# A change to a kernel

A Trainium2 kernel in Tile for eight cores. Each change is traced through the code before it is run; then its result is given, and at the end why.

## The inputs

From the reference program:

~~~python
D_MODEL = 1024
BATCH = 1
SEQ = 1024
DEPTH = 2
HEAD_DIM = 64
MIX_WIDTH = 1024
A_HEADS = 4
A_KV_HEADS = 2
B_HEADS = 4
B_QK_DIM = 32
B_V_DIM = 64
C_HEADS = 4
C_Q_LORA = 256
C_KV_LORA = 128
C_NOPE = 64
C_ROPE = 32
C_V_DIM = 64
D_HEADS = 4
DILATED_CONFIGS = ((128, 1), (512, 4), (2048, 16))
D_FF = 2816
GRID_W = 64
Q_BLOCK = 128
ROPE_THETA = 10000.0
NORM_EPS = 1e-6
IN_SPLITS = (
    A_HEADS * HEAD_DIM, A_KV_HEADS * HEAD_DIM, A_KV_HEADS * HEAD_DIM,
    B_HEADS * 2 * B_QK_DIM, B_HEADS * 2 * B_QK_DIM, B_HEADS * B_V_DIM,
    C_Q_LORA, C_KV_LORA, C_ROPE,
    D_HEADS * HEAD_DIM, D_HEADS * HEAD_DIM, D_HEADS * HEAD_DIM,
)
IN_WIDTH = sum(IN_SPLITS)
kernel_name = 'hybrid_parallel_heads_encoder'
_drawn_inputs = setup_float32
def setup_float32(seed: int = 0) -> dict:
    key = jax.random.key(0)
    ks = jax.random.split(key, 26)
    f32 = jnp.float32
    def nrm(k, shape, fan_in):
        return jax.random.normal(k, shape, f32) * fan_in ** -0.5
    def gain(k, n):
        return 1.0 + 0.02 * jax.random.normal(k, (DEPTH, n), f32)
    return {
        'x': jax.random.normal(ks[0], (BATCH, SEQ, D_MODEL), f32),
        'norm1_g': gain(ks[1], D_MODEL),
        'w_in': nrm(ks[2], (DEPTH, D_MODEL, IN_WIDTH), D_MODEL),
        'a_qn_g': gain(ks[3], HEAD_DIM),
        'a_kn_g': gain(ks[4], HEAD_DIM),
        'b_qn_g': gain(ks[5], B_QK_DIM),
        'b_kn_g': gain(ks[6], B_QK_DIM),
        'b_lam_q1': 0.1 * jax.random.normal(ks[7], (DEPTH, B_QK_DIM), f32),
        'b_lam_k1': 0.1 * jax.random.normal(ks[8], (DEPTH, B_QK_DIM), f32),
        'b_lam_q2': 0.1 * jax.random.normal(ks[9], (DEPTH, B_QK_DIM), f32),
        'b_lam_k2': 0.1 * jax.random.normal(ks[10], (DEPTH, B_QK_DIM), f32),
        'b_sub_g': gain(ks[11], B_V_DIM),
        'c_qa_g': gain(ks[12], C_Q_LORA),
        'c_kva_g': gain(ks[13], C_KV_LORA),
        'c_wqb': nrm(ks[14], (DEPTH, C_Q_LORA, C_HEADS * (C_NOPE + C_ROPE)), C_Q_LORA),
        'c_wkvb': nrm(ks[15], (DEPTH, C_KV_LORA, C_HEADS * (C_NOPE + C_V_DIM)), C_KV_LORA),
        'c_qn_g': gain(ks[16], C_NOPE + C_ROPE),
        'c_kn_g': gain(ks[17], C_NOPE + C_ROPE),
        'd_qn_g': gain(ks[18], HEAD_DIM),
        'd_kn_g': gain(ks[19], HEAD_DIM),
        'w_out': nrm(ks[20], (DEPTH, MIX_WIDTH, D_MODEL), MIX_WIDTH),
        'norm2_g': gain(ks[21], D_MODEL),
        'w_up': nrm(ks[22], (DEPTH, D_MODEL, 2 * D_FF), D_MODEL),
        'conv_w': nrm(ks[23], (DEPTH, 3, 2 * D_FF), 3),
        'conv_b': 0.02 * jax.random.normal(ks[24], (DEPTH, 2 * D_FF), f32),
        'w_down': nrm(ks[25], (DEPTH, D_FF, D_MODEL), D_FF),
    }
def setup_float32(seed=0):
    import zlib
    import numpy as np
    out = dict(_drawn_inputs(seed))
    spreads = {}
    factors = {'norm1_g': 2.96,
     'a_qn_g': 8.0,
     'a_kn_g': 8.0,
     'b_qn_g': 5.798,
     'b_kn_g': 5.506,
     'b_lam_k1': 2.882,
     'b_lam_q2': 5.293,
     'b_lam_k2': 8.0,
     'b_sub_g': 4.718,
     'c_qa_g': 8.0,
     'c_kva_g': 8.0,
     'c_qn_g': 8.0,
     'c_kn_g': 8.0,
     'd_qn_g': 8.0,
     'd_kn_g': 8.0,
     'norm2_g': 2.705,
     'conv_b': 2.761}
    for name, (base, spread) in spreads.items():
        noise = np.random.default_rng([zlib.crc32(name.encode()), seed]).standard_normal(out[name].shape)
        drawn = base * np.exp(spread * noise) if base else spread * noise
        out[name] = jnp.asarray(drawn.astype(out[name].dtype))
    for name, factor in factors.items():
        out[name] = (out[name] * factor).astype(out[name].dtype)
    return out
def setup_inputs():
    return {k: jnp.asarray(v).astype(jnp.bfloat16) for k, v in setup_float32(0).items()}
~~~

## The kernel

This version passes the check below. Parts that the changes do not touch are left out, as marked.

~~~python
import math
from contextlib import ExitStack
import numpy as np
import concourse.bass as bass
from concourse import mybir
F16 = mybir.dt.float16
F32 = mybir.dt.float32
BF = mybir.dt.bfloat16
AF = mybir.ActivationFunctionType
OP = mybir.AluOpType
AX = mybir.AxisListType
P = 128
EPS = 1e-6
GROUPS = [list(range(8))]
RING = 18
MASKED = 30000.0
def input_shard_spec():
    return {"x": (None, ("core_a", "core_b", "hbm"), None)}
def _tables():
    pos = np.arange(1024, dtype=np.float64)
    freq = 1.0 / (10000.0 ** (np.arange(0, 32, 2, dtype=np.float64) / 32))
    def cs(ang):
        c, s = np.cos(ang), np.sin(ang)
        return np.concatenate([c, c], -1), np.concatenate([-s, s], -1)
    cr, sr = cs((pos // 64)[:, None] * freq)
    cc, sc = cs((pos % 64)[:, None] * freq)
    cm, sm = cs(pos[:, None] * freq)
# ... lines 28 to 37 left out
def kernel(tc, ins, outs):
    nc = tc.nc
    with (
        tc.sbuf_pool(name="const", bufs=1) as cp,
        tc.sbuf_pool(name="ring", bufs=RING) as ring,
        tc.sbuf_pool(name="work", bufs=1) as wp,
    ):
        _body(tc, nc, ins, outs[0], cp, ring, wp)
def _body(tc, nc, ins, out, cp, ring, wp):
    V, S, G, T = nc.vector, nc.scalar, nc.gpsimd, nc.tensor
# ... lines 48 to 55 left out
    def big(name="big"):
        return bigpool[0].tile([P, 1024], F32, name=name, tag="big", bufs=2)
    def acc(name="acc"):
        return bigpool[0].tile([P, 512], F32, name=name, tag="sm", bufs=4)
    def small16(name="sm16"):
        return bigpool[0].tile([P, 8, 128], F16, name=name, tag="sm", bufs=4)
    def small32(name="sm32"):
        return bigpool[0].tile([P, 512], F32, name=name, tag="sm", bufs=4)
    def sqt(name="sq"):
        return wp.tile([P, 512], F32, name=name, tag="sq", bufs=2)
    def t2(name="t2"):
        return wp.tile([P, 1024], F16, name=name, tag="t2", bufs=5)
    def tiny(n, name="tiny"):
        return wp.tile([P, n], F32, name=name, tag="tiny%d" % n, bufs=4)
    def wview(name, l, c0, c1, k0, k1):
        return ins[name][l].rearrange("(k p) n -> p k n", p=P)[:, k0:k1, c0:c1]
    def nload(name, l):
        t = wp.tile([P, 1024], BF, name=name, tag="ng", bufs=2)
        nc.sync.dma_start(out=t[:], in_=ins[name][l].partition_broadcast(P))
        return t
    gr = {}
    def bload(name, n, eng=nc.sync):
        t = cp.tile([P, 2, n], BF, name="g_" + name)
        eng.dma_start(out=t[:], in_=ins[name][:, :].partition_broadcast(P))
        gr[name] = t
    PROJ = ([(0, 512)], [(512, 1024)], [(1024, 1280), (2208, 2464)], [(1280, 1696)], [(1696, 2208)])
    PAIRS = (0, 2, 6, 4)
    EARLY = RING - 4
    class Stream:
        def __init__(self):
            self.items, self.order, self.tiles, self.auto = [], [], {}, False
            self.issued, self.nring, self.used_ring, self.pos, self.limit = 0, 0, 0, 0, 0
        def issue(self):
# ... lines 89 to 91 left out
            if spill is None:
                t = ring.tile([P, 2048], BF, name="w", tag="w")
# ... lines 94 to 98 left out
            for o, n, k, src in fn:
                nc.sync.dma_start(out=t[:, o:o + n].rearrange("p (a b) -> p a b", a=k), in_=src)
        def pump(self, n=1000):
            while n > 0 and self.issued < self.limit:
                spill = self.items[self.order[self.issued]][1]
                if spill is None and self.nring - self.used_ring >= RING:
                    return
                self.issue()
                n -= 1
        def get(self):
            if self.pos and self.tiles[self.pos - 1][1]:
                self.used_ring += 1
            if self.auto:
                self.pump()
            while self.pos not in self.tiles:
                self.issue()
            t, _ = self.tiles[self.pos]
            self.pos += 1
            return t
    ws = Stream()
    marks = []
    def plan(l):
        mk = {}
        for cols in PROJ:
            for kh in range(2):
                parts = []
                width = sum(c1 - c0 for c0, c1 in cols)
                o = 0
                for c0, c1 in cols:
                    parts.append((o, 4 * (c1 - c0), 4, wview("w_in", l, c0, c1, 4 * kh, 4 * kh + 4)))
                    o += 4 * (c1 - c0)
                ws.items.append((parts, None))
        mk["in"] = len(ws.items)
        for k2 in PAIRS:
            ws.items.append(([(0, 2048, 2, wview("w_out", l, 0, 1024, k2, k2 + 2))], None))
        mk["out"] = len(ws.items)
        for it in range(11):
            for sd in range(2):
                c0 = 2816 * sd + 256 * it
                ws.items.append(([(0, 2048, 8, wview("w_up", l, c0, c0 + 256, 0, 8))], None))
        mk["up"] = len(ws.items)
        for j in range(11):
            parts = []
            u = 4 * j
            while u < 4 * j + 4:
                q, kk = u // 11, u % 11
                n = min(4 * j + 4 - u, 11 - kk)
                parts.append((512 * (u - 4 * j), 512 * n, 2 * n,
                              wview("w_down", l, 256 * q, 256 * q + 256, 2 * kk, 2 * kk + 2 * n)))
                u += n
            ws.items.append((parts, (lambda j=j: dslot(j)) if j < 10 else None))
        mk["down"] = len(ws.items)
        u0, u1 = mk["out"], mk["up"]
        ws.order += list(range(len(ws.order), u0 + EARLY)) + [u1, u1 + 1, u1 + 2] + list(range(u0 + EARLY, u1))
        mk["mixer"] = len(ws.order)
        ws.order += list(range(u1 + 3, mk["down"]))
        marks.append(mk)
    def dslot(j):
        e, i = [(eA, 0), (eB, 0), (eB, 1), (eCl, 0), (eCl, 1), (eD, 0), (eD, 1), (eC, 0), (eC, 1), (eC, 2)][j]
        return e[:].rearrange("p r f -> p (r f)")[:, 2048 * i:2048 * i + 2048].bitcast(BF)
    plan(0)
    plan(1)
    ws.limit = marks[0]["in"]
    x16 = wp.tile([P, 1024], BF, name="x16", tag="t2", bufs=5)
    nc.sync.dma_start(out=x16[:], in_=ins["x"][0])
    n1g = [None, None]
    n2g = [None, None]
    n1g[0] = nload("norm1_g", 0)
    ident = cp.tile([P, P], F16, name="ident")
    nc.sync.dma_start(out=ident[:], in_=id_d[:, :])
    ws.pump(2)
    bload("a_qn_g", 64)
    bload("a_kn_g", 64)
    rope = cp.tile([P, 192], F32, name="rope")
    nc.sync.dma_start(out=rope[:], in_=rope_d[bass.ds(pid_s, 1)].rearrange("a p n -> (a p) n"))
    ws.pump(1)
    bload("b_qn_g", 32)
    bload("b_kn_g", 32)
    ws.pump(1)
    bload("c_qa_g", 256)
    bload("c_kva_g", 128)
    ws.pump(1)
    bload("d_qn_g", 64)
    bload("d_kn_g", 64)
    ws.pump(1)
    bload("c_qn_g", 96)
    bload("c_kn_g", 96)
    ws.pump(1)
    for nm, n in (("b_lam_q1", 32), ("b_lam_k1", 32), ("b_lam_q2", 32), ("b_lam_k2", 32), ("b_sub_g", 64)):
        bload(nm, n)
    xf = cp.tile([P, 1024], F32, name="xf")
    G.tensor_copy(xf[:], x16[:])
    biasB = cp.tile([P, 1024], F16, name="biasB")
    biasD = cp.tile([P, 4, 1024], F16, name="biasD")
    identb = cp.tile([P, P], BF, name="identb")
    cwraw = cp.tile([88, 4, 128], BF, name="cwraw")
    def late_loads():
        j0 = (7 - pid_s) * 128
        nc.sync.dma_start(out=biasB[:], in_=bias_d[:, 0, bass.ds(j0, 1024)])
        nc.sync.dma_start(out=biasD[:], in_=bias_d[:, 1:5, bass.ds(j0, 1024)])
        nc.sync.dma_start(out=identb[:], in_=idb_d[:, :])
        for l in range(2):
            nc.sync.dma_start(out=cwraw[44 * l:44 * l + 44, 0:3, :], in_=ins["conv_w"][l].rearrange("t (c p) -> c t p", p=P))
            nc.sync.dma_start(out=cwraw[44 * l:44 * l + 44, 3, :], in_=ins["conv_b"][l].rearrange("(c p) -> c p", p=P))
    mA = cp.tile([P, 258], F16, name="mA")
    mB = cp.tile([P, 516], F16, name="mB")
    mC = cp.tile([P, 1284], F16, name="mC")
    mD = cp.tile([P, 516], F16, name="mD")
    eps = cp.tile([P, 1], F32, name="eps")
    V.memset(eps[:], EPS)
    warm = cp.tile([P, 512], F16, name="warm")
    V.memset(warm[:], 0.0)
    for m in (mA, mB, mC, mD):
        G.memset(m[:], 1.0)
    qpA = cp.tile([P, 2, 2, 128], F16, name="qpA")
    qpB = cp.tile([P, 4, 2, 128], F16, name="qpB")
    qpD = cp.tile([P, 2, 2, 128], F16, name="qpD")
    for m in (qpA, qpB, qpD):
        G.memset(m[:], 0.0)
    eA = cp.tile([P, 8, 258], F16, name="eA")
    eB = cp.tile([P, 8, 516], F16, name="eB")
    eC = cp.tile([P, 8, 772], F16, name="eC")
    eCl = cp.tile([P, 8, 512], F16, name="eCl")
    eD = cp.tile([P, 8, 516], F16, name="eD")
    hmine = cp.tile([P, 8, 2], F16, name="hmine")
    halo = cp.tile([P, 10, 16], F16, name="halo")
    G.memset(halo[:], 0.0)
    tabs = [None, None]
    C_a, S_a, C_m, S_m = rope[:, 0:64], rope[:, 64:128], rope[:, 128:160], rope[:, 160:192]
    def make_tables(l):
        d = {}
        TC = cp.tile([P, 6, 64], F32, name="TC%d" % l, tag="TC")
        TS = cp.tile([P, 6, 64], F32, name="TS%d" % l, tag="TS")
        for h0, h1, g, sc in ((0, 4, gr["a_qn_g"], -0.125), (4, 6, gr["a_kn_g"], 1.0)):
            nh = h1 - h0
            gs = cp.tile([P, 64], F32, name="gsA%d_%d" % (l, h0))
            G.tensor_scalar(gs[:], g[:, l, :], sc, None, OP.mult)
            G.tensor_tensor(TC[:, h0:h1, :], gs[:].unsqueeze(1).to_broadcast([P, nh, 64]),
                            C_a.unsqueeze(1).to_broadcast([P, nh, 64]), OP.mult)
            gsv = gs[:].rearrange("p (a x f) -> p a x f", a=2, x=2)
            sv = S_a.rearrange("p (a x f) -> p a x f", a=2, x=2)
            tv = TS[:].rearrange("p h (a x f) -> p h a x f", a=2, x=2)
            for xx in range(2):
                for aa in range(2):
                    G.tensor_tensor(tv[:, h0:h1, aa, xx, :], sv[:, aa, xx, :].unsqueeze(1).to_broadcast([P, nh, 16]),
                                    gsv[:, aa, 1 - xx, :].unsqueeze(1).to_broadcast([P, nh, 16]), OP.mult)
        d["TC"], d["TS"] = TC, TS
        gB = cp.tile([P, 8, 32], F32, name="gB%d" % l)
        gB0 = cp.tile([P, 32], F32, name="gB0%d" % l)
        G.tensor_tensor(gB0[:], gr["b_qn_g"][:, l, :], gr["b_kn_g"][:, l, :], OP.mult)
        for h in range(4):
            G.tensor_scalar(gB[:, 2 * h:2 * h + 2, :], gB0[:].unsqueeze(1).to_broadcast([P, 2, 32]),
                            -(32 ** -0.5) * 2.0 ** (h + 1), None, OP.mult)
        gD = cp.tile([P, 64], F32, name="gD%d" % l)
        G.tensor_tensor(gD[:], gr["d_qn_g"][:, l, :], gr["d_kn_g"][:, l, :], OP.mult)
        G.tensor_scalar(gD[:], gD[:], -0.125, None, OP.mult)
        gC = cp.tile([P, 96], F32, name="gC%d" % l)
        G.tensor_scalar(gC[:], gr["c_qn_g"][:, l, :], -(96 ** -0.5), None, OP.mult)
        gCk = cp.tile([P, 32], F32, name="gCk%d" % l)
        G.tensor_copy(gCk[:], gr["c_kn_g"][:, l, 64:96])
        for nm, gg in (("q", gC[:, 64:96]), ("k", gCk[:])):
            a = cp.tile([P, 32], F32, name="mC%s%d" % (nm, l))
            b = cp.tile([P, 32], F32, name="mS%s%d" % (nm, l))
            G.tensor_tensor(a[:], gg, C_m, OP.mult)
            G.tensor_tensor(b[:, 0:16], gg[:, 16:32], S_m[:, 0:16], OP.mult)
            G.tensor_tensor(b[:, 16:32], gg[:, 0:16], S_m[:, 16:32], OP.mult)
            d["mC" + nm], d["mS" + nm] = a, b
        gCn = cp.tile([P, 64], F32, name="gCn%d" % l)
        G.tensor_tensor(gCn[:], gC[:, 0:64], gr["c_kn_g"][:, l, 0:64], OP.mult)
        li = 0.8 - 0.6 * math.exp(-0.3 * l)
        gsub = cp.tile([P, 64], F32, name="gsub%d" % l)
        G.tensor_scalar(gsub[:], gr["b_sub_g"][:, l, :], 1.0 - li, None, OP.mult)
        lam2 = cp.tile([P, 2, 32], F32, name="lam2%d" % l)
        G.tensor_tensor(lam2[:, 0, :], gr["b_lam_q1"][:, l, :], gr["b_lam_k1"][:, l, :], OP.mult)
        G.tensor_tensor(lam2[:, 1, :], gr["b_lam_q2"][:, l, :], gr["b_lam_k2"][:, l, :], OP.mult)
        d.update(gB=gB, gD=gD, gCn=gCn, gsub=gsub, lam2=lam2, li=li)
        tabs[l] = d
    def lam_tables(l):
        if True:
            d = tabs[l]
            ls = cp.tile([P, 2], F32, name="ls%d" % l)
            V.reduce_sum(out=ls[:], in_=d["lam2"][:], axis=AX.X)
            S.activation(ls[:], ls[:], AF.Exp)
            lv = cp.tile([P, 2], F32, name="lv%d" % l)
            V.memset(lv[:], 1.0)
            V.scalar_tensor_tensor(lv[:, 1:2], ls[:, 1:2], -d["li"], ls[:, 0:1], OP.add, OP.subtract)
            d["lamv"] = lv
    cw = cp.tile([P, 4, 88], F32, name="cw")
    def conv_tables():
        ps = bigpool[0].tile([P, 4, 128], BF, name="cwT", tag="sm", bufs=4)
        for t in range(4):
            T.transpose(ps[:, t, 0:88], cwraw[:, t, :], identb[0:88, 0:88])
        V.tensor_copy(cw[:], ps[:, :, 0:88])
    I32 = mybir.dt.int32
    def rstd_of(ss, n, dim, name):
        def w(nm):
            return wp.tile([P, n], F32, name=name + nm, tag="rs%s%d" % (nm, n), bufs=3)
# ... lines 296 to 303 left out
    def pool_rstd(ss, n, dim, name):
        def w(nm):
            return wp.tile([P, n], F32, name=name + nm, tag="rs%s%d" % (nm, n), bufs=3)
        u, y, a_ = w("u"), w("y"), w("a")
        V.tensor_scalar(u[:], ss, 1.0 / dim, EPS, OP.mult, OP.add)
        V.tensor_scalar(y[:].bitcast(I32), u[:].bitcast(I32), -0.5, float(0x5F1FFFF9), OP.mult, OP.add)
        for c1, c2 in ((0.703952253 * 2.38924456, 0.703952253), (1.5, 0.5)):
            G.tensor_tensor(a_[:], y[:], y[:], OP.mult)
            G.tensor_tensor(a_[:], a_[:], u[:], OP.mult)
            G.tensor_scalar(a_[:], a_[:], -c2, c1, OP.mult, OP.add)
            G.tensor_tensor(y[:], a_[:], y[:], OP.mult)
        return y
    def act_rstd(ss, n, dim, name):
        u = wp.tile([P, n], F32, name=name + "s", tag="rs_s%d" % n, bufs=3)
        S.activation(u[:], ss, AF.Sqrt, bias=eps[:], scale=1.0 / dim)
        V.reciprocal(u[:], u[:])
        return u
    def act_table(func, after=None):
        t = tiny(1, "tab")
        S.activation(t[:], eps[:] if after is None else after, func, bias=eps[:], scale=0.0)
    def keep_warm(n):
        ps = acc("warm")
        for _ in range(n):
            T.matmul(ps[:], lhsT=warm[:, 0:128], rhs=warm[:], start=True, stop=True)
    def row_rstd(l):
        s1 = tiny(1, "s1")
        if l == 0:
            ss = tiny(2, "ss")
            sq = sqt("sqx")
            S.activation(sq[:], x16[:, 0:512], AF.Square, accum_out=ss[:, 0:1])
            sq = sqt("sqx")
            V.tensor_tensor_reduce(out=sq[:], in0=x16[:, 512:1024], in1=x16[:, 512:1024], scale=1.0, scalar=0.0, op0=OP.mult,
                                   op1=OP.add, accum_out=ss[:, 1:2])
            V.tensor_tensor(s1[:], ss[:, 0:1], ss[:, 1:2], OP.add)
        else:
            V.reduce_sum(out=s1[:], in_=ss4[0][:], axis=AX.X)
        return act_rstd(s1[:], 1, 1024, "rx")
    def transposes(dst_ps, src16, n, width=128):
        for i in range(n):
            T.transpose(dst_ps[0:width, i, :], src16[:, i * width:(i + 1) * width], ident[:])
    def norm1(l, lp):
        src = x16 if l == 0 else xf
        if l:
            keep_warm(12)
        else:
            act_table(AF.Sqrt)
        r = row_rstd(l)
        hts = [wp.tile([P, 8, 130], F16, name="hT%d" % i, tag="hT%d" % i, bufs=1) for i in range(2 - l)]
        hs = [t2("h_%d" % i) for i in range(2 - l)]
        h32 = []
        for hf in range(2):
            c = slice(512 * hf, 512 * hf + 512)
            if l == 0:
                h32.append(lp.tile([P, 512], F32, name="h32", tag="pp", bufs=3))
                V.scalar_tensor_tensor(h32[hf][:], src[:, c], r[:], n1g[l][:, c], OP.mult, OP.mult)
                S.activation(hs[0][:, c], h32[hf][:], AF.Copy)
            else:
                V.scalar_tensor_tensor(hs[0][:, c], src[:, c], r[:], n1g[l][:, c], OP.mult, OP.mult)
        for hf in range(2):
            c = slice(512 * hf, 512 * hf + 512)
            if l == 0:
                V.tensor_tensor(hs[1][:, c], h32[hf][:], hs[0][:, c], OP.subtract)
        for hf in range(2):
            for i in range(2 - l):
                ps = small16()
                for j in range(4):
                    T.transpose(ps[:, j, :], hs[i][:, (4 * hf + j) * 128:(4 * hf + j + 1) * 128], ident[:])
                if i or (l and hf):
                    V.tensor_copy(hts[i][:, 4 * hf:4 * hf + 4, 0:128], ps[:, 0:4, :])
                else:
                    S.activation(hts[i][:, 4 * hf:4 * hf + 4, 0:128], ps[:, 0:4, :], AF.Copy)
        return hts
    def hilo(src, n, l, name):
        hi = t2(name + "hi")
        S.activation(hi[:, 0:n], src, AF.Copy)
        if l:
            return [hi]
        lo = t2(name + "lo")
        G.tensor_tensor(lo[:, 0:n], src, hi[:, 0:n], OP.subtract)
        return [hi, lo]
    def qT_tile(n, name):
        return wp.tile([P, n, 128], F16, name=name, tag=name, bufs=1)
    ET = mybir.EngineType
    def layer(l):
        if l == 0:
            make_tables(0)
        d = tabs[l]
        ctx = ExitStack()
        pctx = ExitStack()
        lp = pctx.enter_context(tc.sbuf_pool(name="mixer", bufs=1, reuse_waits="tile"))
        bigpool[0] = pctx.enter_context(tc.psum_pool(name="bigp", bufs=1, reuse_waits="tile"))
        with tc.manual_schedule(engines={ET.PE, ET.DVE, ET.Activation, ET.SP}):
            mixer(l, d, lp)
        pctx.close()
        ffn(l, ctx)
        ctx.close()
    def mixer(l, d, lp):
        hT = norm1(l, lp)
        sends = [eA, eB, eD, eC] + ([eCl] if l == 0 else [])
        cctx = ExitStack()
        cc = cctx.enter_context(tc.collective(replica_groups=GROUPS, shared_outs=[e[:] for e in sends], sems=len(sends)))
        incs = {}
        def send(i, m):
            incs[i] = cc.remote_dma_broadcast_einops(sends[i][:], m, remote_sem=cc.sems[i], repeat="R p f -> S p R f")
        def recv(i):
            cc.wait_inc(cc.sems[i], incs[i], acquire=[sends[i][:]])
        def proj(ps, cols, parts):
            w2 = [ws.get(), ws.get()]
            n = len(parts) * 8
            wo, po = 0, 0
            left = 4
            for c0, c1 in cols:
                m = c1 - c0
                i = 0
                for k in range(8):
                    for h_ in parts:
                        T.matmul(ps[:, po:po + m], lhsT=h_[:, k, 0:128],
                                 rhs=w2[k // 4][:, wo + (k % 4) * m:wo + (k % 4 + 1) * m], start=i == 0, stop=i == n - 1)
                        i += 1
                        left -= 1
                        if left == 0:
                            left = 4
                            yield
                wo += 4 * m
                po += m
        def run(g):
            for _ in g:
                pass
        ws.auto = False
        ws.pump()
        pA = acc("pA")
        run(proj(pA, PROJ[0], hT))
        qkv = pA[:, 0:384].rearrange("p (h d) -> p h d", h=6)
        sqA = sqt("sqA")
        S.activation(sqA[:, 0:384], pA[:, 0:384], AF.Square)
        t1 = lp.tile([P, 6, 64], F32, name="t1", tag="f0", bufs=1)
        r2 = lp.tile([P, 6, 64], F32, name="r2", tag="f1", bufs=1)
        ssA = tiny(6, "ssA")
        V.tensor_tensor(t1[:], qkv, d["TC"][:], OP.mult)
        V.reduce_sum(out=ssA[:], in_=sqA[:, 0:384].rearrange("p (h d) -> p h d", h=6), axis=AX.X)
        uA = wp.tile([P, 6], F32, name="uA", tag="uA", bufs=2)
        S.activation(uA[:], ssA[:], AF.Sqrt, bias=eps[:], scale=1.0 / 64)
        pv = pA[:, 0:384].rearrange("p (h x f) -> p h x f", x=2, f=16)
        tv = d["TS"][:].rearrange("p h (a x f) -> p (h a) x f", a=2, x=2)
        rv = r2[:].rearrange("p h (a x f) -> p (h a) x f", a=2, x=2)
        for xx in range(2):
            V.tensor_tensor(rv[:, :, xx, :], pv[:, :, 1 - xx, :], tv[:, :, xx, :], OP.mult)
        V.reciprocal(uA[:], uA[:])
        V.tensor_tensor(t1[:], t1[:], r2[:], OP.add)
        S.activation(mA[:, 128:258].rearrange("p (h e) -> p h e", h=2)[:, :, 0:64],
                     pA[:, 384:512].rearrange("p (h d) -> p h d", h=2), AF.Copy)
        qk = t2("qkA")
        V.tensor_tensor(qk[:, 0:256].rearrange("p (g v d) -> p v g d", g=2, v=2),
                        t1[:, 0:4, :].rearrange("p (v g) d -> p v g d", v=2),
                        uA[:, 0:4].rearrange("p (v g) -> p v g", v=2).unsqueeze(3).to_broadcast([P, 2, 2, 64]), OP.mult)
        V.tensor_tensor(qk[:, 256:384].rearrange("p (h d) -> p h d", h=2), t1[:, 4:6, :],
                        uA[:, 4:6].unsqueeze(2).to_broadcast([P, 2, 64]), OP.mult)
        pB = acc("pB")
        run(proj(pB, PROJ[1], hT))
        ps = small16()
        for i in (2, 0, 1):
            T.transpose(ps[:, i, :], qk[:, i * 128:(i + 1) * 128], ident[:])
        S.activation(mA[:, 0:128], ps[:, 2, :], AF.Copy)
        send(0, mA[:, :])
        for v in range(2):
            V.tensor_copy(qpA[64 * v:64 * v + 64, v, :, :], ps[64 * v:64 * v + 64, 0:2, :])
        def qk_norm(ps_, nh, dh, nm, late):
            sq_ = sqt("sq" + nm)
            S.activation(sq_[:], ps_[:], AF.Square)
            ss_ = tiny(2 * nh, "ss" + nm)
            V.reduce_sum(out=ss_[:], in_=sq_[:].rearrange("p (h d) -> p h d", d=dh), axis=AX.X)
            r_ = (pool_rstd if late else act_rstd)(ss_[:], 2 * nh, dh, "r" + nm)
            return r_
        def qk_scale(ps_, r_, nh, dh, gq, nm, late):
            n_ = lp.tile([P, 256], F32, name="n" + nm, tag="f2", bufs=1)
            pv_ = ps_[:].rearrange("p (h d) -> p h d", d=dh)
            o16 = t2("qk" + nm)
            V.tensor_tensor(o16[:, 256:512].rearrange("p (h d) -> p h d", d=dh), pv_[:, nh:, :],
                            r_[:, nh:].unsqueeze(2).to_broadcast([P, nh, dh]), OP.mult)
            V.tensor_tensor(n_[:].rearrange("p (h d) -> p h d", d=dh), pv_[:, 0:nh, :],
                            r_[:, 0:nh].unsqueeze(2).to_broadcast([P, nh, dh]), OP.mult)
            (G if late else V).tensor_tensor(o16[:, 0:256].rearrange("p (h d) -> p h d", d=dh),
                                             n_[:].rearrange("p (h d) -> p h d", d=dh), gq, OP.mult)
            return o16
        def qk_T1(o16, ps2):
            for i in (2, 3, 0, 1):
                T.transpose(ps2[:, i, :], o16[:, i * 128:(i + 1) * 128], ident[:])
            return ps2
        def qk_T2(ps2, m):
            S.activation(m[:, 0:256].rearrange("p (a b) -> p a b", a=2), ps2[:, 2:4, :], AF.Copy)
        def qk_T3(ps2, dh, qp):
            for v in range(P // dh):
                V.tensor_copy(qp[dh * v:dh * v + dh, v, :, :], ps2[dh * v:dh * v + dh, 0:2, :])
        rB_ = qk_norm(pB, 8, 32, "B", False)
        act_table(AF.Exp)
        qkB = qk_scale(pB, rB_, 8, 32, d["gB"][:], "B", False)
        pV = acc("pV")
        run(proj(pV, PROJ[2], [hT[0]]))
        S.activation(mB[:, 256:516].rearrange("p (h e) -> p h e", h=4)[:, :, 0:64],
                     pV[:, 0:256].rearrange("p (h d) -> p h d", h=4), AF.Copy)
        S.activation(mD[:, 256:516].rearrange("p (h e) -> p h e", h=4)[:, :, 0:64],
                     pV[:, 256:512].rearrange("p (h d) -> p h d", h=4), AF.Copy)
        pC = acc("pC")
        run(proj(pC, PROJ[3], hT))
        psB = qk_T1(qkB, small16())
        qk_T2(psB, mB)
        send(1, mB[:, :])
        recv(0)
        def c_lat():
            st["ssc"] = ssc = tiny(4, "ssc")
            sq = sqt("sqc")
            for i, (a, b, sc) in enumerate(((0, 256, 1 / 16), (256, 384, 128 ** -0.5), (384, 416, 1.0))):
                S.activation(sq[:, a:b], pC[:, a:b], AF.Square, scale=sc, accum_out=ssc[:, i:i + 1])
            st["rl"] = pool_rstd(ssc[:, 0:2], 2, 1, "rl")
        cl = lp.tile([P, 416], F32, name="cl", tag="f3", bufs=1)
        def c_cl():
            rl = st["rl"]
            V.scalar_tensor_tensor(cl[:, 0:256], pC[:, 0:256], rl[:, 0:1], gr["c_qa_g"][:, l, :], OP.mult, OP.mult)
            V.scalar_tensor_tensor(cl[:, 256:384], pC[:, 256:384], rl[:, 1:2], gr["c_kva_g"][:, l, :], OP.mult, OP.mult)
            S.activation(cl[:, 384:416], pC[:, 384:416], AF.Copy)
            st["clp"] = hilo(cl[:, 0:384], 384, l, "cl")
        if l == 0:
            lam_tables(0)
        cwq = cp.tile([P, 2, 384], BF, name="cwq", tag="cwq")
        nc.sync.dma_start(out=cwq[:], in_=ins["c_wqb"][l].rearrange("(k p) n -> p k n", p=P))
        cwkv = cp.tile([P, 512], BF, name="cwkv", tag="cwkv")
        nc.sync.dma_start(out=cwkv[:], in_=ins["c_wkvb"][l])
        if l == 0:
            late_loads()
        st = {}
        st["pD"] = acc("pD")
        gD = proj(st["pD"], PROJ[4], hT)
        n2g[l] = nload("norm2_g", l)
        ws.limit = marks[l]["mixer"]
        def gate(m, n):
            nc.sync.keepalive_nop([nc.sync.lower_ap(m)])
            ws.pump(n)
        def pull(n):
            def f():
                for _ in range(n):
                    next(gD, None)
            return f
        def acc16(name):
            return acc(name)[:].bitcast(F16).rearrange("p (a b) -> p a b", a=8)
        def c_T():
            st["ps"] = acc16("clTp")
            for i, c_ in enumerate(st["clp"]):
                for j in range(3):
                    T.transpose(st["ps"][:, 3 * i + j, :], c_[:, j * 128:(j + 1) * 128], ident[:])
        def c_Tc():
            st["clT"] = []
            for i in range(2 - l):
                t = qT_tile(3, "clT%d" % i)
                S.copy(t[:], st["ps"][:, 3 * i:3 * i + 3, :])
                st["clT"].append(t)
        def c_q():
            st["pQ"] = acc("pQ")
            clT = st["clT"]
            i = 0
            for k in range(2):
                for t in clT:
                    T.matmul(st["pQ"][:, 0:384], lhsT=t[:, k, :], rhs=cwq[:, k, :], start=i == 0, stop=i == 2 * len(clT) - 1)
                    i += 1
        def c_kv():
            st["pK"] = acc("pK")
            clT = st["clT"]
            for i, t in enumerate(clT):
                T.matmul(st["pK"][:], lhsT=t[:, 2, :], rhs=cwkv[:], start=i == 0, stop=i == len(clT) - 1)
        def d_norm():
            st["rD"] = qk_norm(st["pD"], 4, 64, "D", True)
        def d_scale():
            st["qkD"] = qk_scale(st["pD"], st["rD"], 4, 64, d["gD"][:].unsqueeze(1).to_broadcast([P, 4, 64]), "D", True)
        def d_T():
            st["ps"] = qk_T1(st["qkD"], acc16("dTp"))
        def d_Tc():
            qk_T2(st["ps"], mD)
            send(2, mD[:, :])
            qk_T3(st["ps"], 64, qpD)
        def c_stat():
# ... lines 583 to 591 left out
            rot = lp.tile([P, 2, 32], F32, name="rot", tag="rot", bufs=1)
# ... lines 593 to 597 left out
        def c_k():
            kvv = st["pK"][:].rearrange("p (h e) -> p h e", h=4)
            r8 = st["r8"]
            kn = lp.tile([P, 4, 96], F32, name="kn", tag="f0", bufs=1)
# ... lines 602 to 605 left out
            qn = lp.tile([P, 4, 96], F32, name="qn", tag="f1", bufs=1)
# ... lines 607 to 610 left out
            qf = lp.tile([P, 4, 96], F32, name="qf", tag="f2", bufs=1)
            qr = lp.tile([P, 4, 32], F32, name="qr", tag="qr", bufs=1)
            G.tensor_tensor(qf[:, :, 0:64], qn[:, :, 0:64], d["gCn"][:].unsqueeze(1).to_broadcast([P, 4, 64]), OP.mult)
# ... lines 614 to 618 left out
            st["qf"] = qf
        def c_kT():
            st["ps"] = acc16("kTp")
            for i, kp in enumerate(st["kparts"]):
                for h in range(4):
                    T.transpose(st["ps"][0:96, 4 * i + h, :], kp[:, h * 96:h * 96 + 96], ident[:])
        def c_kTc():
            for i in range(2 - l):
                off = 772 * i
# ... lines 628 to 630 left out
            if l == 0:
                send(4, mC[:, 772:1284])
        def c_qs():
            st["qparts"] = hilo(st["qf"][:].rearrange("p h e -> p (h e)"), 384, l, "qC")
        qTC = [qT_tile(4, "qTC%d" % i) for i in range(2 - l)]
        def c_qT():
            st["ps"] = acc16("qTp")
            for i, qp in enumerate(st["qparts"]):
                for h in range(4):
                    T.transpose(st["ps"][0:96, 4 * i + h, :], qp[:, h * 96:h * 96 + 96], ident[:])
        def c_qTc():
            for i in range(2 - l):
                V.tensor_copy(qTC[i][0:96], st["ps"][0:96, 4 * i:4 * i + 4, :])
        mix = wp.tile([P, 1024], F16, name="mix", tag="mix", bufs=1)
        obf = wp.tile([P, 4, 64], F32, name="obf", tag="obf", bufs=1)
        def kview(e, n, c0):
            return lambda hf: e[0:n, 4 * hf:4 * hf + 4, c0:c0 + 128]
        def scaled(dst, o, rec, act):
            if act:
                S.activation(dst, o[:, 0:64], AF.Copy, scale=rec[:])
            else:
                V.tensor_scalar(dst, o[:, 0:64], rec[:], None, OP.mult)
        def put(dst):
            return lambda o, rec, act: scaled(dst, o, rec, act)
        def putB(h, s2):
            def f(o, rec, act):
                if s2 == 0:
                    scaled(obf[:, h, :], o, rec, act)
                else:
                    tb = wp.tile([P, 64], F32, name="tb", tag="tb", bufs=2)
# ... lines 661 to 688 left out
        tiles = tA + tB + tD + tC
        NT = len(tiles)
        def e_S(u):
            u["s"] = big("S")
            n = len(u["terms"])
            for hf in range(2):
                for ti, (lh, rf) in enumerate(u["terms"]):
                    T.matmul(u["s"][:, hf * 512:hf * 512 + 512].rearrange("p (r k) -> p r k", r=4), lhsT=lh, rhs=rf(hf),
                             start=ti == 0, stop=ti == n - 1)
# ... lines 698 to 705 left out
        def e_E(u):
            u["p"] = lp.tile([P, 1024], F16, name="p", tag="pp", bufs=3)
            S.activation(u["p"][:], u["s"][:], AF.Exp, bias=u["ng"][:], scale=-1.0)
        def e_X(u):
            u["o"] = small32("pto")
            u["ptv"] = u["o"][:].bitcast(F16).rearrange("p (k q) -> p k q", k=8)
            for i in range(8):
                T.transpose(u["ptv"][:, i, :], u["p"][:, i * 128:(i + 1) * 128], ident[:])
        def e_C(u, act):
            u["pt"] = lp.tile([P, 8, 128], F16, name="pT", tag="pT", bufs=3)
            if act:
                S.activation(u["pt"][:], u["ptv"], AF.Copy)
            else:
                V.tensor_copy(u["pt"][:], u["ptv"])
        def e_PV(u):
            for j in range(8):
                T.matmul(u["o"][:, 0:65], lhsT=u["pt"][:, j, :], rhs=u["ev"][:, j, u["vo"]:u["vo"] + 65],
                         start=j == 0, stop=j == 7)
# ... lines 724 to 732 left out
        mixT = wp.tile([P, 8, 128], F16, name="mixT", tag="t2", bufs=5)
        def mix_T(ii):
            ps = big("mixTp")[:].bitcast(F16).rearrange("p (x a b) -> p x a b", x=2, a=8)
            for n_, i in enumerate(ii):
                x_ = 1 if len(ii) > 1 and n_ == len(ii) - 1 else 0
                for j in range(2):
                    k = PAIRS[i] + j
                    T.transpose(ps[:, x_, 2 * (0 if x_ else n_) + j, :], mix[:, k * 128:(k + 1) * 128], ident[:])
            for n_, i in enumerate(ii):
                x_ = 1 if len(ii) > 1 and n_ == len(ii) - 1 else 0
                k = PAIRS[i]
                (S.copy if x_ else V.tensor_copy)(mixT[:, k:k + 2, :], ps[:, x_, 2 * (0 if x_ else n_):2 * (0 if x_ else n_) + 2, :])
        def out_mm(i):
            if i == 0:
                st["bo"] = [acc("pO%d" % hf) for hf in range(2)]
            w = ws.get()
            for hf in range(2):
                for j in range(2):
                    T.matmul(st["bo"][hf][:], lhsT=mixT[:, PAIRS[i] + j, :],
                             rhs=w[:, 1024 * j + 512 * hf:1024 * j + 512 * hf + 512],
                             start=i == 0 and j == 0, stop=i == 3 and j == 1)
        bg = {}
        def at(t, *fs):
            bg.setdefault(t, []).extend(fs)
        pe = {}
        def pe_at(t, *fs):
            pe.setdefault(t, []).extend(fs)
        if l == 0:
            ws.pump(1)
        at(-2, c_lat)
        pe_at(-1, pull(2 - l))
        at(-1, lambda: qk_T3(psB, 32, qpB))
        pe_at(0, pull(2 - l))
        at(0, c_cl)
        at(1, d_norm)
        pe_at(2, c_T)
        at(2, c_Tc)
        at(3, d_scale)
        pe_at(5, d_T)
        at(5, d_Tc)
        pe_at(6, c_q, c_kv)
        at(6, c_stat)
        at(8, c_k)
        at(9, c_qs)
        pe_at(10, c_kT)
        at(10, c_kTc)
        pe_at(11, c_qT)
        at(11, c_qTc)
        if l == 0:
            at(13, conv_tables)
        at(-2, lambda: gate(mA[:, :], 2))
        at(-1, lambda: gate(mB[:, :], 2))
        at(14, subnorm)
        def tile_at(t):
            return tiles[t] if 0 <= t < NT else None
        waits = {2: [1], 9: [2], 13: [3, 4] if l == 0 else [3]}
        for t in range(-2, NT + 2):
            for i in waits.get(t, []):
                recv(i)
            if t == 9 and l == 0:
                make_tables(1)
            if t == 12 and l == 0:
                lam_tables(1)
            if tile_at(t):
                e_E(tiles[t])
            if tile_at(t + 1):
                e_R(tiles[t + 1])
            for f in pe.get(t, []):
                f()
            if tile_at(t - 1):
                e_X(tiles[t - 1])
            act_c = t % 2 == 0 and t < NT - 1
            if tile_at(t - 2):
                e_PV(tiles[t - 2])
                rec = tiny(1, "rec")
                V.reciprocal(rec[:], tiles[t - 2]["o"][:, 64:65])
            if t >= NT and tile_at(t - 2):
                tiles[t - 2]["fin"](tiles[t - 2]["o"], rec, False)
            if tile_at(t - 1) and not act_c:
                e_C(tiles[t - 1], False)
            if t < NT and tile_at(t - 2):
                tiles[t - 2]["fin"](tiles[t - 2]["o"], rec, not act_c)
            if tile_at(t - 1) and act_c:
                e_C(tiles[t - 1], True)
            if tile_at(t + 2):
                e_S(tiles[t + 2])
            if tile_at(t - 2) and tiles[t - 2]["reg"] is not None:
                gate(tiles[t - 2]["reg"], 2 if tiles[t - 2]["ev"] is eB else 1)
            if t == NT:
                act_table(AF.Sqrt)
                mix_T([0, 1, 2])
                keep_warm(3)
            if t == NT + 1:
                out_mm(0)
                out_mm(1)
            for f in bg.get(t, []):
                f()
        cctx.close()
        mix_T([3])
        out_mm(2)
        out_mm(3)
        keep_warm(8)
        ss = tiny(2, "ss")
        for hf in range(2):
# ... lines 837 to 841 left out
        for hf in range(2):
            c = slice(512 * hf, 512 * hf + 512)
            xg.append(lp.tile([P, 512], F32, name="xg", tag="pp", bufs=3))
# ... lines 845 to 848 left out
        rs = wp.tile([P, 1], F32, name="rs2", tag="rs2", bufs=2)
# ... lines 850 to 854 left out
        h2T = wp.tile([P, 8, 130], F16, name="h2T", tag="hT1", bufs=1)
# ... lines 856 to 869 left out
        ws.limit = marks[l + 1]["in"] if l == 0 else len(ws.items)
        ws.auto = True
        nc.sync.keepalive_nop([nc.sync.lower_ap(hmine[:])])
        with tc.collective(replica_groups=GROUPS, shared_outs=[halo[:, 1:9, :]], sems=1) as c2:
            inc = c2.remote_dma_broadcast_einops(halo[:, 1:9, :], hmine[:].rearrange("p k e -> p (k e)"),
# ... lines 875 to 884 left out
    def ffn(l, ctx):
        h2T = h2Ts[0]
        fp = ctx.enter_context(tc.sbuf_pool(name="ffn", bufs=1, reuse_waits="tile"))
        fpp = ctx.enter_context(tc.psum_pool(name="ffnp", bufs=1, reuse_waits="tile"))
        gT = fp.tile([P, 22, 128], F16, name="gT", tag="gT", bufs=1)
        for it in range(11):
            u16 = fp.tile([P, 4, 128], F16, name="u16", tag="u16", bufs=3)
            for side in range(2):
                w = ws.get().rearrange("p (k c) -> p k c", k=8)
                pu = fpp.tile([P, 512], F32, name="pU", tag="pU", bufs=8)
                for c in range(2):
                    reg = pu[:, 130 * c:130 * c + 130]
                    for k in range(8):
                        T.matmul(reg, lhsT=w[:, k, 128 * c:128 * c + 128], rhs=h2T[:, k, :], start=k == 0, stop=k == 7)
                ts_ = []
                for c in range(2):
                    reg = pu[:, 130 * c:130 * c + 130]
                    ch = 44 * l + 22 * side + 2 * it + c
                    t = fp.tile([P, 128], F32, name="ct", tag="ct", bufs=10)
                    ts_.append(t)
                    S.activation(t[:], reg[:, 1:129], AF.Identity, bias=cw[:, 3, ch:ch + 1], scale=cw[:, 1, ch:ch + 1])
                for c, t in enumerate(ts_):
                    reg = pu[:, 130 * c:130 * c + 130]
                    ch = 44 * l + 22 * side + 2 * it + c
                    V.scalar_tensor_tensor(t[:], reg[:, 0:128], cw[:, 0, ch:ch + 1], t[:], OP.mult, OP.add)
                    V.scalar_tensor_tensor(u16[:, 2 * side + c, :], reg[:, 2:130], cw[:, 2, ch:ch + 1], t[:], OP.mult, OP.add)
            sg = fp.tile([P, 2, 128], F16, name="sg", tag="sg", bufs=2)
# ... lines 912 to 916 left out
        y = wp.tile([P, 1024], BF, name="y", tag="t2", bufs=5)
        if l:
            evs = [ring.tile([P, 2048], BF, name="w", tag="w")[:].rearrange("p (r f) -> p r f", r=8) for _ in range(4)]
            cc = yctx.enter_context(tc.collective(replica_groups=GROUPS, shared_outs=evs, sems=4))
        incs = []
        def gathered(q):
            cc.wait_inc(cc.sems[q], incs[q], acquire=[evs[q]])
            nc.sync.dma_start(out=out[0].rearrange("(r p) n -> p r n", p=P)[:, :, 256 * q:256 * q + 256], in_=evs[q])
# ... lines 925 to 927 left out
        for u in range(44):
# ... lines 929 to 931 left out
            if kk == 0:
                bd = fpp.tile([P, 512], F32, name="pDn%d" % q, tag="pU", bufs=8)
# ... lines 934 to 957 left out
~~~

## The check

Each version is built for the chip and then run in the instruction-level simulator with its race detector on. The run must end, and the outputs must be finite and agree with the reference within bounds. A version can fail by a data race, a semaphore race, a deadlock, NaN or inf, wrong values, a read of memory that it has not written, or a refusal by the build. The simulator fills memory that was never written with NaN and refuses most reads of bytes that still belong to an earlier tile. Tile gives a tile its slot at its first write; tiles of one tag take their slots in the order in which the code first writes them, while other ready work may be reordered; a deadlock over slots is found when the kernel is built. The race detector takes semaphore waits and drains, with what follows from them, as order. Queue order serves between TensorE's matmuls and transposes, except in the row-tile case below; on another engine it does not order a compute instruction's write after an earlier compute instruction's read, whatever the distance. It also counts as data races, when nothing orders them, two engines on one PSUM bank and 32-partition quadrant, reads included; two matmuls from different row tiles of one tiling mode into one bank and quadrant; and two Pool instructions in which different Q7 cores both read or both write the same 16 partitions, the cores being counted from each operand's start partition. A wait on an engine's compute instruction covers its earlier compute instructions. Most reads of SBUF or PSUM bytes last written under another tensor's name are refused, padding included.

## Change 1, to the kernel above

~~~diff
--- before.py
+++ after.py
@@ -158,7 +158,7 @@
         return e[:].rearrange("p r f -> p (r f)")[:, 2048 * i:2048 * i + 2048].bitcast(BF)
     plan(0)
     plan(1)
-    ws.limit = marks[0]["in"]
+    ws.limit = marks[0]["in"] - 2
     x16 = wp.tile([P, 1024], BF, name="x16", tag="t2", bufs=5)
     nc.sync.dma_start(out=x16[:], in_=ins["x"][0])
     n1g = [None, None]
@@ -166,7 +166,7 @@
     n1g[0] = nload("norm1_g", 0)
     ident = cp.tile([P, P], F16, name="ident")
     nc.sync.dma_start(out=ident[:], in_=id_d[:, :])
-    ws.pump(2)
+    ws.pump(1)
     bload("a_qn_g", 64)
     bload("a_kn_g", 64)
     rope = cp.tile([P, 192], F32, name="rope")
@@ -174,18 +174,11 @@
     ws.pump(1)
     bload("b_qn_g", 32)
     bload("b_kn_g", 32)
-    ws.pump(1)
+    ws.pump(6)
     bload("c_qa_g", 256)
     bload("c_kva_g", 128)
-    ws.pump(1)
     bload("d_qn_g", 64)
     bload("d_kn_g", 64)
-    ws.pump(1)
-    bload("c_qn_g", 96)
-    bload("c_kn_g", 96)
-    ws.pump(1)
-    for nm, n in (("b_lam_q1", 32), ("b_lam_k1", 32), ("b_lam_q2", 32), ("b_lam_k2", 32), ("b_sub_g", 64)):
-        bload(nm, n)
     xf = cp.tile([P, 1024], F32, name="xf")
     G.tensor_copy(xf[:], x16[:])
     biasB = cp.tile([P, 1024], F16, name="biasB")
@@ -193,6 +186,10 @@
     identb = cp.tile([P, P], BF, name="identb")
     cwraw = cp.tile([88, 4, 128], BF, name="cwraw")
     def late_loads():
+        bload("c_qn_g", 96)
+        bload("c_kn_g", 96)
+        for nm, n in (("b_lam_q1", 32), ("b_lam_k1", 32), ("b_lam_q2", 32), ("b_lam_k2", 32), ("b_sub_g", 64)):
+            bload(nm, n)
         j0 = (7 - pid_s) * 128
         nc.sync.dma_start(out=biasB[:], in_=bias_d[:, 0, bass.ds(j0, 1024)])
         nc.sync.dma_start(out=biasD[:], in_=bias_d[:, 1:5, bass.ds(j0, 1024)])
@@ -225,30 +222,36 @@
     G.memset(halo[:], 0.0)
     tabs = [None, None]
     C_a, S_a, C_m, S_m = rope[:, 0:64], rope[:, 64:128], rope[:, 128:160], rope[:, 160:192]
-    def make_tables(l):
+    def make_tablesA(l, E):
         d = {}
         TC = cp.tile([P, 6, 64], F32, name="TC%d" % l, tag="TC")
         TS = cp.tile([P, 6, 64], F32, name="TS%d" % l, tag="TS")
         for h0, h1, g, sc in ((0, 4, gr["a_qn_g"], -0.125), (4, 6, gr["a_kn_g"], 1.0)):
             nh = h1 - h0
             gs = cp.tile([P, 64], F32, name="gsA%d_%d" % (l, h0))
-            G.tensor_scalar(gs[:], g[:, l, :], sc, None, OP.mult)
-            G.tensor_tensor(TC[:, h0:h1, :], gs[:].unsqueeze(1).to_broadcast([P, nh, 64]),
+            E.tensor_scalar(gs[:], g[:, l, :], sc, None, OP.mult)
+            E.tensor_tensor(TC[:, h0:h1, :], gs[:].unsqueeze(1).to_broadcast([P, nh, 64]),
                             C_a.unsqueeze(1).to_broadcast([P, nh, 64]), OP.mult)
             gsv = gs[:].rearrange("p (a x f) -> p a x f", a=2, x=2)
             sv = S_a.rearrange("p (a x f) -> p a x f", a=2, x=2)
             tv = TS[:].rearrange("p h (a x f) -> p h a x f", a=2, x=2)
             for xx in range(2):
                 for aa in range(2):
-                    G.tensor_tensor(tv[:, h0:h1, aa, xx, :], sv[:, aa, xx, :].unsqueeze(1).to_broadcast([P, nh, 16]),
+                    E.tensor_tensor(tv[:, h0:h1, aa, xx, :], sv[:, aa, xx, :].unsqueeze(1).to_broadcast([P, nh, 16]),
                                     gsv[:, aa, 1 - xx, :].unsqueeze(1).to_broadcast([P, nh, 16]), OP.mult)
         d["TC"], d["TS"] = TC, TS
+        tabs[l] = d
+    def make_tablesB(l):
+        d = tabs[l]
         gB = cp.tile([P, 8, 32], F32, name="gB%d" % l)
         gB0 = cp.tile([P, 32], F32, name="gB0%d" % l)
         G.tensor_tensor(gB0[:], gr["b_qn_g"][:, l, :], gr["b_kn_g"][:, l, :], OP.mult)
         for h in range(4):
             G.tensor_scalar(gB[:, 2 * h:2 * h + 2, :], gB0[:].unsqueeze(1).to_broadcast([P, 2, 32]),
                             -(32 ** -0.5) * 2.0 ** (h + 1), None, OP.mult)
+        d["gB"] = gB
+    def make_tablesC(l):
+        d = tabs[l]
         gD = cp.tile([P, 64], F32, name="gD%d" % l)
         G.tensor_tensor(gD[:], gr["d_qn_g"][:, l, :], gr["d_kn_g"][:, l, :], OP.mult)
         G.tensor_scalar(gD[:], gD[:], -0.125, None, OP.mult)
@@ -271,8 +274,7 @@
         lam2 = cp.tile([P, 2, 32], F32, name="lam2%d" % l)
         G.tensor_tensor(lam2[:, 0, :], gr["b_lam_q1"][:, l, :], gr["b_lam_k1"][:, l, :], OP.mult)
         G.tensor_tensor(lam2[:, 1, :], gr["b_lam_q2"][:, l, :], gr["b_lam_k2"][:, l, :], OP.mult)
-        d.update(gB=gB, gD=gD, gCn=gCn, gsub=gsub, lam2=lam2, li=li)
-        tabs[l] = d
+        d.update(gD=gD, gCn=gCn, gsub=gsub, lam2=lam2, li=li)
     def lam_tables(l):
         if True:
             d = tabs[l]
@@ -346,6 +348,7 @@
         if l:
             keep_warm(12)
         else:
+            keep_warm(14)
             act_table(AF.Sqrt)
         r = row_rstd(l)
         hts = [wp.tile([P, 8, 130], F16, name="hT%d" % i, tag="hT%d" % i, bufs=1) for i in range(2 - l)]
@@ -385,20 +388,21 @@
         return wp.tile([P, n, 128], F16, name=name, tag=name, bufs=1)
     ET = mybir.EngineType
     def layer(l):
-        if l == 0:
-            make_tables(0)
-        d = tabs[l]
         ctx = ExitStack()
         pctx = ExitStack()
         lp = pctx.enter_context(tc.sbuf_pool(name="mixer", bufs=1, reuse_waits="tile"))
         bigpool[0] = pctx.enter_context(tc.psum_pool(name="bigp", bufs=1, reuse_waits="tile"))
         with tc.manual_schedule(engines={ET.PE, ET.DVE, ET.Activation, ET.SP}):
-            mixer(l, d, lp)
+            mixer(l, lp)
         pctx.close()
         ffn(l, ctx)
         ctx.close()
-    def mixer(l, d, lp):
+    def mixer(l, lp):
         hT = norm1(l, lp)
+        if l == 0:
+            make_tablesA(0, V)
+            make_tablesB(0)
+        d = tabs[l]
         sends = [eA, eB, eD, eC] + ([eCl] if l == 0 else [])
         cctx = ExitStack()
         cc = cctx.enter_context(tc.collective(replica_groups=GROUPS, shared_outs=[e[:] for e in sends], sems=len(sends)))
@@ -430,7 +434,8 @@
             for _ in g:
                 pass
         ws.auto = False
-        ws.pump()
+        if l:
+            ws.pump()
         pA = acc("pA")
         run(proj(pA, PROJ[0], hT))
         qkv = pA[:, 0:384].rearrange("p (h d) -> p h d", h=6)
@@ -465,6 +470,10 @@
             T.transpose(ps[:, i, :], qk[:, i * 128:(i + 1) * 128], ident[:])
         S.activation(mA[:, 0:128], ps[:, 2, :], AF.Copy)
         send(0, mA[:, :])
+        if l == 0:
+            nc.sync.keepalive_nop([nc.sync.lower_ap(mA[:, :])])
+            ws.limit = marks[0]["in"]
+            ws.pump()
         for v in range(2):
             V.tensor_copy(qpA[64 * v:64 * v + 64, v, :, :], ps[64 * v:64 * v + 64, 0:2, :])
         def qk_norm(ps_, nh, dh, nm, late):
@@ -503,13 +512,13 @@
                      pV[:, 0:256].rearrange("p (h d) -> p h d", h=4), AF.Copy)
         S.activation(mD[:, 256:516].rearrange("p (h e) -> p h e", h=4)[:, :, 0:64],
                      pV[:, 256:512].rearrange("p (h d) -> p h d", h=4), AF.Copy)
-        pC = acc("pC")
-        run(proj(pC, PROJ[3], hT))
         psB = qk_T1(qkB, small16())
         qk_T2(psB, mB)
         send(1, mB[:, :])
         recv(0)
         def c_lat():
+            st["pC"] = pC = acc("pC")
+            run(proj(pC, PROJ[3], hT))
             st["ssc"] = ssc = tiny(4, "ssc")
             sq = sqt("sqc")
             for i, (a, b, sc) in enumerate(((0, 256, 1 / 16), (256, 384, 128 ** -0.5), (384, 416, 1.0))):
@@ -517,22 +526,23 @@
             st["rl"] = pool_rstd(ssc[:, 0:2], 2, 1, "rl")
         cl = lp.tile([P, 416], F32, name="cl", tag="f3", bufs=1)
         def c_cl():
-            rl = st["rl"]
+            rl, pC = st["rl"], st["pC"]
             V.scalar_tensor_tensor(cl[:, 0:256], pC[:, 0:256], rl[:, 0:1], gr["c_qa_g"][:, l, :], OP.mult, OP.mult)
             V.scalar_tensor_tensor(cl[:, 256:384], pC[:, 256:384], rl[:, 1:2], gr["c_kva_g"][:, l, :], OP.mult, OP.mult)
             S.activation(cl[:, 384:416], pC[:, 384:416], AF.Copy)
             st["clp"] = hilo(cl[:, 0:384], 384, l, "cl")
-        if l == 0:
-            lam_tables(0)
         cwq = cp.tile([P, 2, 384], BF, name="cwq", tag="cwq")
         nc.sync.dma_start(out=cwq[:], in_=ins["c_wqb"][l].rearrange("(k p) n -> p k n", p=P))
         cwkv = cp.tile([P, 512], BF, name="cwkv", tag="cwkv")
         nc.sync.dma_start(out=cwkv[:], in_=ins["c_wkvb"][l])
         if l == 0:
             late_loads()
+            make_tablesC(0)
         st = {}
-        st["pD"] = acc("pD")
-        gD = proj(st["pD"], PROJ[4], hT)
+        def projD():
+            st["pD"] = acc("pD")
+            yield from proj(st["pD"], PROJ[4], hT)
+        gD = projD()
         n2g[l] = nload("norm2_g", l)
         ws.limit = marks[l]["mixer"]
         def gate(m, n):
@@ -759,25 +769,26 @@
             pe.setdefault(t, []).extend(fs)
         if l == 0:
             ws.pump(1)
-        at(-2, c_lat)
-        pe_at(-1, pull(2 - l))
+        at(-1, c_lat)
         at(-1, lambda: qk_T3(psB, 32, qpB))
         pe_at(0, pull(2 - l))
-        at(0, c_cl)
+        pe_at(1, pull(2 - l))
+        at(1, c_cl)
         at(1, d_norm)
-        pe_at(2, c_T)
-        at(2, c_Tc)
+        pe_at(3, c_T)
+        at(3, c_Tc)
         at(3, d_scale)
+        at(3, lambda: lam_tables(l))
+        pe_at(4, c_q, c_kv)
+        at(4, c_stat)
         pe_at(5, d_T)
         at(5, d_Tc)
-        pe_at(6, c_q, c_kv)
-        at(6, c_stat)
-        at(8, c_k)
-        at(9, c_qs)
-        pe_at(10, c_kT)
-        at(10, c_kTc)
-        pe_at(11, c_qT)
-        at(11, c_qTc)
+        at(6, c_k)
+        at(7, c_qs)
+        pe_at(8, c_kT)
+        at(8, c_kTc)
+        pe_at(9, c_qT)
+        at(9, c_qTc)
         if l == 0:
             at(13, conv_tables)
         at(-2, lambda: gate(mA[:, :], 2))
@@ -789,10 +800,6 @@
         for t in range(-2, NT + 2):
             for i in waits.get(t, []):
                 recv(i)
-            if t == 9 and l == 0:
-                make_tables(1)
-            if t == 12 and l == 0:
-                lam_tables(1)
             if tile_at(t):
                 e_E(tiles[t])
             if tile_at(t + 1):
@@ -817,7 +824,7 @@
             if tile_at(t + 2):
                 e_S(tiles[t + 2])
             if tile_at(t - 2) and tiles[t - 2]["reg"] is not None:
-                gate(tiles[t - 2]["reg"], 2 if tiles[t - 2]["ev"] is eB else 1)
+                gate(tiles[t - 2]["reg"], {6: 0, 10: 3}.get(t - 2, 2) if tiles[t - 2]["ev"] is eB else 1)
             if t == NT:
                 act_table(AF.Sqrt)
                 mix_T([0, 1, 2])
@@ -887,6 +894,10 @@
         fp = ctx.enter_context(tc.sbuf_pool(name="ffn", bufs=1, reuse_waits="tile"))
         fpp = ctx.enter_context(tc.psum_pool(name="ffnp", bufs=1, reuse_waits="tile"))
         gT = fp.tile([P, 22, 128], F16, name="gT", tag="gT", bufs=1)
+        if l == 0:
+            make_tablesA(1, G)
+            make_tablesB(1)
+            make_tablesC(1)
         for it in range(11):
             u16 = fp.tile([P, 4, 128], F16, name="u16", tag="u16", bufs=3)
             for side in range(2):
~~~

### Trace

**1. The diff, in order.**
- `ws.limit` becomes 8, and the pumps become 1, 1 and 6.
- The c_qn, c_kn, b_lam and b_sub loads move into `late_loads`.
- `make_tables` splits into A (engine `E`), B and C. For layer 0, A runs on V and B on G after `norm1`, and C on G after `late_loads`. For layer 1 all three run at the start of `ffn(0)`. Tags TC and TS have one slot each.
- `keep_warm(14)` is added for layer 0, which adds one tile of PSUM tag "sm" (4 slots).
- A `keepalive_nop` on mA, a limit of 10 and a pump follow `send(0)`.
- The pC projection moves into `c_lat`, now at t=-1. pD is created inside the generator, pulled at t=0 and 1.
- `c_cl` goes 0→1, `c_T/c_Tc` 2→3, `c_q, c_kv, c_stat` 6→4, `c_k` 8→6, `c_qs` 9→7, `c_kT` 10→8, `c_qT` 11→9. `d_T/d_Tc` stay at 5.
- `lam_tables(l)` moves to t=3 in both layers.
- The gate counts at B tiles 6 and 10 become 0 and 3.

**2. Weight stream.** Before the mixer the pumps issue 1+1+6 = 8 items. PROJ[0] and PROJ[1] get items 0 to 3. After `send(0)` the limit is 10, and items 8 and 9 are issued. PROJ[2] gets 4 and 5, `c_lat` gets 6 and 7, and the D generator gets 8 and 9. The order PROJ 2, 3, 4 is kept, so each `get` meets its own item. The next pumps give 11, then 13 at t=-2 and 15 at t=-1, the totals of the earlier code.

**3. Can the new gate counts bring a spill into eA or eB early?** The spills stand at order places 28 to 30. Once PROJ[4] is taken, `pos` is 10 and `used_ring` is 9, so `self.nring - self.used_ring >= RING` stops the pump at 27 ring tiles in layer 0. `out_mm(0)` comes after the last gate. No gate in layer 0 can reach a spill, whatever `reg` holds.

**4. Tables and names.** A needs a_qn_g, a_kn_g and rope. B needs b_qn_g and b_kn_g. All of these are loaded before the mixer. C needs rope, d_qn, d_kn (early) and c_qn, c_kn, b_sub, b_lam, whose `bload` runs in `late_loads` one line before `make_tablesC(0)`. `d = tabs[l]` follows A and B, and `d["gB"]` is set before `qk_scale`. `d["gD"]` is read at t=3, after C. V's operands in A are SBUF tiles starting at partition 0, which is legal for that engine. `lamv` is set at t=3, while the first B tile's `fin` is at t=6; the rest of `putB` is left out. The TC slot for layer 1 waits on the layer 0 reads, which are long past.

**5. Pulls.** For layer 0, PROJ[4] is 16 matmuls in four yields; two pulls at t=0 and two at t=1 emit all 16 before `d_norm` at t=1. For layer 1, 8 matmuls in two yields are likewise complete.

**6. Does the moved schedule still fit four "sm" slots?** "big" takes 2 tiles of 2 banks and "sm" 4 of one bank, which fills the eight banks that the Trainium skill's PSUM page gives per partition. Inside `manual_schedule` PE, DVE and Activation keep code order. Write p_k for tile k's `pto`, taken in `e_X` at t=k+1 and held until `fin` at t=k+2. At each t the PE order is pe hooks, `e_X(t-1)`, `e_PV(t-2)`, `e_S`, then bg.
- t=-1: pC. psB ends with `qk_T3`.
- t=0: pD. Live: pC, pD.
- t=1: p0. Live: pC, pD, p0. `c_cl` ends pC.
- t=2: p1. Live: pD, p0, p1. `fin` ends p0.
- t=3: clTp, then p2. Live: pD, p1, clTp, p2, which is four. `fin` ends p1, `c_Tc` ends clTp, `d_scale` ends pD.
- t=4: pQ, pK, then p3. Live: p2, pQ, pK, p3, which is four. `fin` ends p2.
- t=5: `d_T` takes dTp. Live: p3, pQ, pK, dTp, which is four. Then `e_X(4)` asks for p4, a fifth.

**7. Can any of the four end before `e_X(4)`?**
- pK is read in `c_k` by `kvv = st["pK"]...`, in the bg of t=6. DVE reaches `c_k` after `e_C(4)` of t=5, which reads what `e_X(4)` writes.
- p3 ends with `fin` of tile 3, after `e_PV(tiles[3 - 0])`, that is, t-2=3 at t=5. That PV stands behind `e_X(4)` on PE.
- dTp ends with `qk_T2` on Activation and `qk_T3` on V, in the bg of t=5. At t=5 `act_c` is false, so `fin` of tile 3 runs with `act=True`. For an A tile the `scaled` form puts it on Activation ahead of `qk_T2`, and it waits for PV(3). On V, `e_C(4)` stands ahead of `qk_T3` and waits for `e_X(4)` directly. dTp therefore cannot end first, whichever engine `fin` uses.
- pQ depends on the omitted parts of `c_stat` and `c_k`. `qn`, a [P,4,96] tile, is created in `c_k`, and the only printed maker of 384 q columns is `c_q`. The one tile printed in `c_stat` is `rot`, of 2×32. `c_stat` produces the statistics (`st["r8"]` is read in `c_k`), so the scaled q most plausibly reads pQ at t=6 on DVE, again behind `e_C(4)`.

**8. Check of the count against the earlier schedule.** There `c_q, c_kv` stood at 6. At t=5 the live tiles were p3, dTp and p4. At t=6 to 8 they were pQ, pK and two `pto` tiles, four at most. Only the move to 4 across the unmoved `d_T` at 5 gives five.

**9. Remaining places.** At t=6, 8 and 9 one extra tile joins two `pto` tiles once pQ and pK are gone, which fits. The warm tile in `norm1` has no reader and frees itself. The nop on mA has its Activation writes ahead of it in code and makes no cycle with SP.

**10. Weighing.** Steps 2 to 5 close. Step 6 gives a demand for a fifth slot, with p3, pK and dTp certainly held behind the requester, and pQ held unless an unseen line lets it go at t=4. The cycle is PE `e_X(4)` → slot → DVE `c_k` → `e_C(4)` → `e_X(4)`. It arises on every schedule, in layer 0, and would be met when the build assigns slots. The forecast is a deadlock.

Verdict before the run: it deadlocks (chance of passing: 8 in 100).

### Result

The version deadlocked.

~~~text
concourse.bass_interp.DeadlockException: Deadlock detected!
Tile pto_728 (needed by I-729, InstMatmult from kernel.py::723) is waiting for a slot of tag 'sm' of pool 'bigp' (bufs=4); all of that tag's slots are held by dTp_723, pK_662, pQ_657, pto_665.
If the tiles on a line above must be live at the same time, raise bufs= for their tag or give some of them another tag.
Core 0, ins I-730, InstMatmult from kernel.py::723 deadlocked waiting for instruction I-729, InstMatmult from kernel.py::723 to start in instruction I-730
Core 0, ins I-731, InstMatmult from kernel.py::723 deadlocked waiting for instruction I-730, InstMatmult from kernel.py::723 to start in instruction I-731
Core 0, ins I-733, InstMatmult from kernel.py::723 deadlocked waiting for instruction I-729, InstMatmult from kernels/tile_own_1
~~~

## Trying a fix

Steps 6 and 7 found this fault. `pto_728` is p4 of `e_X(4)`; its four `sm` slots are held by `dTp_723`, `pK_662`, `pQ_657` and `pto_665`, which is p3. A repair must keep `dTp` outside the span of `pQ` and `pK`; t=7, after `c_k`, keeps every moved C step.

~~~diff
--- before.py
+++ after.py
@@ -782,6 +782,6 @@
         pe_at(4, c_q, c_kv)
         at(4, c_stat)
-        pe_at(5, d_T)
-        at(5, d_Tc)
+        pe_at(7, d_T)
+        at(7, d_Tc)
         at(6, c_k)
         at(7, c_qs)
~~~

At t=4, 5 and 6 `pQ`, `pK` and two `pto` tiles make four; at t=7 `dTp` joins two `pto` tiles, provided the left-out part of `c_k` is the last reader of `pQ`. `qkD` now stays in tag `t2` beside the K parts, within five slots, and `d_T` precedes `c_qs`. `send(2)` still precedes `recv(2)` at t=9, and `st["ps"]` is consumed before `c_kT`. A fault hidden behind the deadlock remains the main risk. Chance of passing: 82 in 100.

The patched version passed the check.

The run confirms that moving `d_T` and `d_Tc` to t=7 removes the deadlock, and the check finds no second fault; it was not run on a chip. The word "must" in the try is too strict: with only one of `pQ` and `pK` live beside `dTp`, p3 and p4 would still fit four slots. The patch cures the fault and keeps every moved C step. It gives up two trips between `send(2)` and `recv(2)`. The last reader of `pQ` and the making of `kparts`, on which the forecast's slot counts rest, are in left-out lines.

## Why change 1 failed

The rule is that a tile needs a slot at its first write, and the request deadlocks when every slot of its tag is held by a tile whose last use waits, directly or through other engines, for the instruction that asks. The tag `sm` has `bufs=4`, tiles of one tag are first written in code order, and `manual_schedule` keeps PE, DVE and Activation in code order, so `e_X(4)` cannot be passed by the work that would free a slot. Before the change `c_q, c_kv` came at t=6, after `d_Tc` of t=5 in code order, so dTp's last uses did not wait for the instructions that ask for pQ and pK.

On a chip. The build stops while the instructions are being ordered, so no program exists and nothing reaches a chip.

The trace in hindsight. Step 6 decided it, and step 7 closed the escapes; both hold.

A side remark in step 9 is false: "At t=6, 8 and 9 one extra tile joins two `pto` tiles once pQ and pK are gone". At t=6 no printed hook takes an `sm` tile, and pQ and pK are still live until `c_k` runs in that trip's background; the extra tiles come at 8 and 9. Step 7 also quotes `e_PV(tiles[3 - 0])`, which is not a line of the kernel; the line is `e_PV(tiles[t - 2])`, and the tile it names at t=5, tile 3, is right.

Step 7 rested on left-out `c_stat` and `c_k` lines for pQ; the message settles that doubt, since pQ was still held.

To carry over. When a change moves a producer of tiles of a shared PSUM tag to another trip of a software pipeline, recount the live tiles of that tag trip by trip, including the users left where they were. Where a request finds all slots held, ask whether at least one holder's last use can finish without the instruction that asks. The build deadlocks if every holder's last use stands behind that instruction on an engine kept in code order or waits for it through another engine.
